# A change to a kernel

A Trainium2 kernel in Tile for eight cores. Each change is traced through the code before it is run; then its result is given, and at the end why.

## The inputs

From the reference program:

~~~python
D_MODEL = 1024
BATCH = 1
SEQ = 256
DEPTH = 1
DEC_BATCH = 1
DEC_SEQ = 1024
PAST_LEN = 128
HEAD_DIM = 64
A_HEADS = 8
A_KV_HEADS = 2
A_WINDOW = 128
B_GROUPS = ((128, 1), (512, 4), (2048, 16))
B_HEADS_PER_GROUP = 4
B_HEADS = B_HEADS_PER_GROUP * len(B_GROUPS)
N_BIAS_HEADS = A_HEADS + B_HEADS
REL_BUCKETS = 32
REL_MAX_DISTANCE = 1024
D_FF = 4 * D_MODEL
A_Q = A_HEADS * HEAD_DIM
A_KV = A_KV_HEADS * HEAD_DIM
B_W = B_HEADS * HEAD_DIM
B_OUT = B_HEADS_PER_GROUP * HEAD_DIM
IN_COLS = A_Q + 2 * A_KV + 3 * B_W + 2 * D_MODEL
RMS_EPS = 1e-6
NEG_INF = -1e30
kernel_name = 'hybrid_gated_window_dilated_encoder'
_drawn_inputs = setup_float32
def setup_float32(seed: int = 0) -> dict:
    key = jax.random.key(0)
    ks = jax.random.split(key, 14)
    def nrm(k, shape, scale):
        return scale * jax.random.normal(k, shape, jnp.float32)
    return {
        'x_prompt': nrm(ks[0], (BATCH, SEQ, D_MODEL), 1.0),
        'x_sample': nrm(ks[1], (DEC_BATCH, DEC_SEQ, D_MODEL), 1.0),
        'rel_bias': nrm(ks[2], (REL_BUCKETS, N_BIAS_HEADS), 0.5),
        'g_mix': 1.0 + nrm(ks[3], (DEPTH, D_MODEL), 0.05),
        'w_in': nrm(ks[4], (DEPTH, D_MODEL, IN_COLS), D_MODEL ** -0.5),
        'b_gate': nrm(ks[5], (DEPTH, 2 * D_MODEL), 0.1),
        'w_branch_a': nrm(ks[6], (DEPTH, A_Q, D_MODEL), A_Q ** -0.5),
        'w_branch_b': nrm(ks[7], (DEPTH, B_OUT, D_MODEL), B_OUT ** -0.5),
        'w_out': nrm(ks[8], (DEPTH, D_MODEL, D_MODEL), D_MODEL ** -0.5),
        'attn_sink': nrm(ks[9], (DEPTH, A_HEADS), 0.5),
        'g_mlp': 1.0 + nrm(ks[10], (DEPTH, D_MODEL), 0.05),
        'w_up': nrm(ks[11], (DEPTH, D_MODEL, D_FF), D_MODEL ** -0.5),
        'w_down': nrm(ks[12], (DEPTH, D_FF, D_MODEL), D_FF ** -0.5),
        'g_final': 1.0 + nrm(ks[13], (D_MODEL,), 0.05),
    }
def setup_float32(seed=0):
    import zlib
    import numpy as np
    out = dict(_drawn_inputs(seed))
    spreads = {}
    factors = {'g_mix': 6.058, 'b_gate': 8.0, 'attn_sink': 8.0, 'g_mlp': 4.64}
    for name, (base, spread) in spreads.items():
        noise = np.random.default_rng([zlib.crc32(name.encode()), seed]).standard_normal(out[name].shape)
        drawn = base * np.exp(spread * noise) if base else spread * noise
        out[name] = __import__('jax').numpy.asarray(drawn.astype(out[name].dtype))
    for name, factor in factors.items():
        out[name] = (out[name] * factor).astype(out[name].dtype)
    return out
def setup_inputs():
    return {k: jnp.asarray(v).astype(jnp.bfloat16) for k, v in setup_float32(0).items()}
~~~

## The kernel

This version passes the check below.

~~~python
import numpy as np
import ml_dtypes
from concourse import mybir
import concourse.bass as bass
from concourse.masks import make_identity
BF = mybir.dt.bfloat16
F16 = mybir.dt.float16
F32 = mybir.dt.float32
ACT = mybir.ActivationFunctionType
ALU = mybir.AluOpType
GROUPS = [list(range(8))]
D = 1024
W = 512
C = 256
NEG = -8.0e30
EPS = 1e-6
def input_shard_spec():
    return {}
def _bucket(rel):
    half, max_exact = 16, 8
    n = np.abs(rel)
    large = max_exact + (np.log(np.maximum(n, 1) / max_exact) / np.log(1024 / max_exact) * (half - max_exact)).astype(np.int32)
    large = np.minimum(large, half - 1)
    return (np.where(rel > 0, half, 0) + np.where(n < max_exact, n, large)).astype(np.int32)
def _lines():
    d = np.arange(W) - C
    out = np.zeros((33, 9, W), np.float32)
    def put(i, steps, valid, scale):
        b = _bucket(steps * scale)
        for x in range(W):
            if valid[x]:
                out[b[x], i, x] = 8.0
            else:
                out[32, i, x] = NEG
    put(0, 2 * d - 1, np.abs(2 * d - 1) <= 64, 1)
    put(1, 2 * d, np.abs(2 * d) <= 64, 1)
    put(2, 2 * d + 1, np.abs(2 * d + 1) <= 64, 1)
    put(3, d, np.abs(d) <= 128, 1)
    put(4, 2 * d, np.abs(2 * d) <= 64, 4)
    put(5, 2 * d + 1, np.abs(2 * d + 1) <= 64, 4)
    put(6, d // 2, (d % 2 == 0) & (np.abs(d // 2) <= 64), 16)
    put(7, d // 2, (d % 2 == 0) & (np.abs(d // 2) <= 64), 4)
    put(8, d // 8, (d % 8 == 0) & (np.abs(d // 8) <= 64), 16)
    return out.reshape(33, 9 * W).astype(ml_dtypes.bfloat16)
LINE_COL = [1, 1, 0, 2, 2, 3, 2, 3]
def kernel(tc, ins, outs):
    nc = tc.nc
    xs_d, xp_d = ins["x_sample"][0], ins["x_prompt"][0]
    w_in, w_a, w_b, w_o = ins["w_in"][0], ins["w_branch_a"][0], ins["w_branch_b"][0], ins["w_out"][0]
    w_up, w_dn = ins["w_up"][0], ins["w_down"][0]
    onehot_d = nc.inline_tensor(_lines(), name="bias_onehot")
    blk = (np.arange(128)[:, None] % 32 == np.arange(128)[None, :] % 32).astype(np.float32)
    blk_d = nc.inline_tensor(blk, name="blk_ones")
    lines_d = nc.dram_tensor("bias_lines", [8, W], BF)
    pid = nc.sync.partition_id()
    pa = nc.scalar.partition_id()
    as_, aj_ = pa % 2, pa // 2
    pg = nc.gpsimd.partition_id()
    from contextlib import ExitStack
    with ExitStack() as st, nc.allow_non_contiguous_dma(reason="small vectors"):
        cst = st.enter_context(tc.sbuf_pool(name="cst", bufs=1))
        wk = st.enter_context(tc.sbuf_pool(name="wk", bufs=1))
        rg = st.enter_context(tc.sbuf_pool(name="rg", bufs=1))
        ps = st.enter_context(tc.psum_pool(name="ps", bufs=1))
        L0 = 81920
        def pmm(*a, **k):
            return tc.keep_in_program_order(nc.tensor.matmul(*a, **k))
        def ptp(*a, **k):
            return tc.keep_in_program_order(nc.tensor.transpose(*a, **k))
        def p_tr(dt=BF):
            return ps.tile([128, 512 if dt == F32 else 1024], dt, name="ptr", tag="tr", bufs=2)
        def p_mm():
            return ps.tile([128, 512], F32, name="pmm", tag="mm", bufs=2)
        def p_s():
            return ps.tile([128, 512], F32, name="pss", tag="s", bufs=2)
        xo1 = cst.tile([128, D], BF, name="xo1")
        xo2 = cst.tile([32, D], BF, name="xo2")
        nc.sync.dma_start(out=xo1[:], in_=xs_d[bass.ds(pid * 128, 128), :])
        nc.sync.dma_start(out=xo2[:], in_=xp_d[bass.ds(pid * 32, 32), :])
        tab = cst.tile([33, 4], BF, name="tab")
        nc.vector.memset(tab[:], 1.0)
        oneh = rg.tile([33, 8 * W], BF, name="oneh", offset=L0 + 40960)
        snk_b = cst.tile([128, 1], BF, name="snk_b")
        vec = cst.tile([8, 128], BF, name="vec")
        vec2 = cst.tile([24, 128], BF, name="vec2")
        vdma = nc.gpsimd.dma_start(out=vec[0:8, :], in_=ins["g_mix"][0].rearrange("(a b) -> a b", b=128))
        ident = cst.tile([128, 128], BF, name="ident")
        make_identity(nc, ident[:])
        for out, in_ in ((tab[0:32, 0:1], ins["rel_bias"][:, bass.ds(pa, 1)]),
                         (tab[0:32, 1:4], ins["rel_bias"][:, bass.ds(aj_ + 8, 3, step=4)]),
                         (oneh[:, 0:2 * W], onehot_d[:, bass.ds((1 - as_) * W, 2 * W)]),
                         (oneh[:, 2 * W:8 * W], onehot_d[:, 3 * W:9 * W])):
            tc.keep_in_program_order(nc.scalar.dma_start(out=out, in_=in_))
        ident16 = cst.tile([128, 128], F16, name="ident16")
        nc.vector.tensor_copy(ident16[:], ident[:])
        ident2 = cst.tile([128, 128], BF, name="ident2")
        nc.vector.tensor_scalar_mul(ident2[:], ident[:], 2.0)
        mhalf = cst.tile([128, 1], F32, name="mhalf")
        nc.vector.memset(mhalf[:], -0.5)
        zer = cst.tile([1, 512], BF, name="zer")
        nc.vector.memset(zer[:], 0.0)
        slots = list(range(10)) + list(range(10)) + list(range(10, 17)) + [0, 1, 2]
        nxt = [0]
        def wchunk():
            n = nxt[0]
            nxt[0] += 1
            return rg.tile([128, 4096], BF, name=f"ch{n}", offset=8192 * slots[n])
        def load(out, in_, after=()):
            d = nc.sync.dma_start(out=out, in_=in_)
            tc.keep_in_program_order(d)
            hold_for(d, after)
            return d
        def hold_for(d, after):
            for e in after:
                tc.add_manual_dep(d.ins, e.ins.name, mybir.DependencyInfo(mybir.DependencyClass.Sync, mybir.DependencyReason.DATA), reason="keep the DMA queue short for the exchange")
        qcols = [(0, 256), (512, 768), (1536, 2304), (1024, 1280), (1792, 2048), (2560, 2816)]
        qch = []
        def load_q(g, after=()):
            t = wchunk()[:].rearrange("p (a k f) -> p a k f", a=2, k=8)
            for i, c0 in enumerate(qcols[g]):
                for h in range(2):
                    load(t[:, i, 4 * h:4 * h + 4, :], w_in[512 * h:512 * h + 512, c0:c0 + 256].rearrange("(k p) f -> p k f", p=128), after)
                qch.append(t[:, i])
        gch = []
        def load_g(g, after=()):
            t = wchunk()[:].rearrange("p (k f) -> p k f", k=8)
            for h in range(4):
                load(t[:, 2 * h:2 * h + 2, :], w_in[256 * h:256 * h + 256, 3072 + 512 * g:3584 + 512 * g].rearrange("(k p) f -> p k f", p=128), after)
            gch.append(t)
        for g in range(4):
            load_q(g)
        hT = cst.tile([128, 8, 160], F16, name="hT")
        pvv = p_tr()
        ptp(pvv[:, 0:8], vec[:], ident[0:8, 0:8])
        gT = cst.tile([128, 8], BF, name="gT")
        nc.vector.tensor_copy(gT[:], pvv[:, 0:8])
        for x, p, c0 in ((xo1, 128, 0), (xo2, 32, 128)):
            junk = wk.tile([128, D], BF, name="junk", tag="junk", bufs=1)
            ss = wk.tile([128, 1], F32, name="ss", tag="ss", bufs=2)
            nc.scalar.activation(junk[0:p], x[:], ACT.Square, accum_out=ss[0:p])
            rs = wk.tile([128, 1], F32, name="rs", tag="rs", bufs=2)
            nc.gpsimd.tensor_scalar(rs[0:p], ss[0:p], EPS * D, None, op0=ALU.add)
            nc.gpsimd.tensor_tensor(out=rs[0:p], in0=rs[0:p], in1=mhalf[0:p], op=ALU.pow)
            xh = rg.tile([128, D], F16, name="xh", tag="xh", bufs=2, offset=L0 + 49152)
            nc.vector.tensor_scalar(xh[0:p], x[:], rs[0:p], 32.0, op0=ALU.mult, op1=ALU.mult)
            for h in range(2):
                pt = p_tr(F16)
                for k in range(4):
                    kk = 4 * h + k
                    ptp(pt[:, p * k:p * k + p], xh[0:p, 128 * kk:128 * kk + 128], ident16[0:p, 0:p])
                nc.vector.tensor_tensor(out=hT[:, 4 * h:4 * h + 4, c0:c0 + p], in0=pt[:, 0:4 * p].rearrange("p (k f) -> p k f", k=4),
                                        in1=gT[:, 4 * h:4 * h + 4].unsqueeze(2).to_broadcast([128, 4, p]), op=ALU.mult)
        for out, in_ in ((vec2[0:8, :], ins["g_mlp"][0].rearrange("(a b) -> a b", b=128)), (vec2[8:24, :], ins["b_gate"][0].rearrange("(a b) -> a b", b=128)),
                         (snk_b[:], ins["attn_sink"][:, bass.ds(pg, 1)].to_broadcast([128, 1]))):
            tc.keep_in_program_order(nc.gpsimd.dma_start(out=out, in_=in_))
        lines = rg.tile([128, 2, W], BF, name="lines", offset=L0 + 53248)
        for t in range(2):
            pl = p_s()
            for c in range(4):
                i = 4 * t + c
                pmm(pl[32 * c:32 * c + 32, :], lhsT=tab[:, LINE_COL[i]:LINE_COL[i] + 1].to_broadcast([33, 32]), rhs=oneh[:, i * W:(i + 1) * W], start=True, stop=True, tile_position=(0, 32 * c))
            nc.vector.tensor_copy(lines[:, t, :], pl[:])
        nc.gpsimd.dma_start(out=lines_d.rearrange("(t c) w -> c t w", c=4), in_=lines[0:128:32])
        def skew(li, f0, nf):
            return bass.AP(tensor=lines_d, offset=li * W + C + f0 - 127, ap=[[1, 128], [1, nf]])
        flip = cst.tile([128, 128], BF, name="flip")
        nc.gpsimd.memset(flip[:], 0.0)
        nc.gpsimd.affine_select(out=flip[:], in_=flip[:], compare_op=ALU.not_equal, fill=1.0, base=-127, pattern=[[1, 128]], channel_multiplier=1)
        gq = nc.gpsimd
        TR = rg.tile([128, 1664], BF, name="TR", offset=L0 + 36864)
        TT = cst.tile([128, 1664], BF, name="TT")
        def multi(li, f0, nl, nf):
            return bass.AP(tensor=lines_d, offset=li * W + C + f0 - 127, ap=[[1, 128], [W, nl], [1, nf]])
        gq.dma_start(out=TR[:, 0:384], in_=skew(2, -128, 384))
        gq.dma_start(out=TR[:, 384:896].rearrange("p (a f) -> p a f", a=2), in_=multi(0, -64, 2, 256))
        gq.dma_start(out=TR[:, 896:1024], in_=skew(4, -1, 128))
        gq.dma_start(out=TR[:, 1024:1280].rearrange("p (a f) -> p a f", a=2), in_=multi(3, 0, 2, 128))
        gq.dma_start(out=TR[:, 1280:1664].rearrange("p (a f) -> p a f", a=3), in_=multi(5, 0, 3, 128))
        TA = TT[:, 0:384]
        T1 = TT[:, 384:896].rearrange("p (a k) -> p k a", a=2)
        T2 = [TT[:, 1024:1280].rearrange("p (a k) -> p a k", a=2), TT[:, 896:1152].rearrange("p (a k) -> p a k", a=2)]
        T3, TP2, TP3 = TT[:, 1280:1408], TT[:, 1408:1536], TT[:, 1536:1664]
        nsink = cst.tile([128, 1], F32, name="nsink")
        nc.vector.tensor_scalar_mul(nsink[:], snk_b[:], -1.0)
        snd1 = rg.tile([128, 8, 480], F16, name="snd1", offset=L0)
        snd2 = rg.tile([128, 8, 240], F16, name="snd2", offset=L0 + 7680)
        r1 = rg.tile([128, 8, 480], F16, name="r1", offset=L0 + 11520)
        r2 = rg.tile([128, 8, 240], F16, name="r2", offset=L0 + 19200)
        def rd(h, out, in_):
            if h == 0:
                return nc.scalar.copy(out, in_)
            return nc.vector.tensor_copy(out, in_)
        def qkv(pc):
            for _ in qkv_steps(pc):
                pass
            return qdone[pc]
        qdone = {}
        def qkv_steps(pc):
            last = qdone[pc] = []
            pq = p_mm()
            for m in range(2):
                if m:
                    yield
                for k in range(8):
                    pmm(pq[:, 160 * m:160 * m + 160], lhsT=qch[pc][:, k, 128 * m:128 * m + 128], rhs=hT[:, k, :], start=(k == 0), stop=(k == 7))
            split = pc in (4, 5, 10, 11)
            for hf in range(2):
                src = pq[64 * hf:64 * hf + 64, 0:320]
                e = hf if split else pc % 2
                if pc < 2:
                    last[:] = [rd(e, snd1[0:64, 4 * pc + hf:4 * pc + hf + 3:2, 0:160], src.rearrange("p (m f) -> p m f", m=2))]
                elif pc == 2:
                    for m in range(2):
                        last[:] = [rd(e, snd1[0:64, 4 * hf:4 * hf + 4, 160 + 160 * m:320 + 160 * m], src[:, 160 * m:160 * m + 160].unsqueeze(1).to_broadcast([64, 4, 160]))]
                elif pc in (4, 5):
                    c = 160 * (pc - 3)
                    for m in range(2):
                        d = 4 * m + 2 * hf
                        last.append(rd(e, snd1[64:128, d:d + 2, c:c + 160], src[:, 160 * m:160 * m + 160].unsqueeze(1).to_broadcast([64, 2, 160])))
                else:
                    if pc == 3:
                        o, c = snd1[64:128], 0
                    else:
                        r0 = 64 * ((pc - 6) % 2)
                        o, c = snd2[r0:r0 + 64], 80 * ((pc - 6) // 2)
                    for m in range(2):
                        d = 4 * m + 2 * hf
                        last.append(rd(e, o[:, d:d + 2, c:c + 80], src[:, 160 * m:160 * m + 160].rearrange("p (i two) -> p two i", two=2)))
        def exchange(dst, src):
            with tc.collective(replica_groups=GROUPS, shared_outs=[dst[:]], sems=1) as cc:
                (rsem,) = cc.sems
                inc = cc.remote_dma_broadcast_einops(dst[:], src[:], remote_sem=rsem, rearrange="R P S F -> S P R F")
                cc.wait_inc(rsem, inc, acquire=[dst[:]])
        nc.gpsimd.memset(snd1[64:128, :, 80:160], 0.0)
        send = cst.tile([128, 8, 160], BF, name="send")
        nc.gpsimd.memset(send[64:128, :, 80:160], 0.0)
        recv = cst.tile([128, 8, 160], BF, name="recv")
        done = [qkv(pc) for pc in range(6)]
        exchange(r1, snd1)
        load_q(4)
        load_q(5, done[4] + done[5])
        done = []
        for pc in range(6, 8):
            qkv(pc)
        pvv = p_tr()
        ptp(pvv[:, 0:24], vec2[:], ident[0:24, 0:24])
        hg = cst.tile([128, 8], F32, name="hg")
        nc.vector.tensor_scalar_mul(hg[:], pvv[:, 0:8], 0.5)
        hb = cst.tile([128, 16], F32, name="hb")
        nc.vector.tensor_scalar_mul(hb[:], pvv[:, 8:24], 0.5)
        for i, (lo, hi) in enumerate(((0, 384), (384, 896), (896, 1280), (1280, 1664))):
            pl = p_s()
            pmm(pl[:, 0:hi - lo], lhsT=flip[:], rhs=TR[:, lo:hi], start=True, stop=True)
            nc.scalar.copy(TT[:, lo:hi], pl[:, 0:hi - lo])
        load_g(0)
        load_g(1)
        QC = rg.tile([128, 768], F16, name="QC", offset=L0 + 23040)
        QK23 = rg.tile([128, 3, 640], F16, name="QK23", offset=L0 + 24576)
        VP = rg.tile([128, 256], F16, name="VP", offset=L0 + 28416)
        VV = rg.tile([128, 10, 128], F16, name="VV", offset=L0 + 28928)
        V23 = rg.tile([128, 5, 128], F16, name="V23", offset=L0 + 31488)
        def prep1():
            nc.vector.tensor_copy(QC[64:128, 0:512].rearrange("p (r f) -> p r f", r=8), r1[64:128, :, 0:64])
            nc.vector.tensor_copy(QC[64:128, 512:640].rearrange("p (r f) -> p r f", r=8), r1[64:128, :, 64:80])
            nc.vector.tensor_copy(QC[0:64, 512:768].rearrange("p (r f) -> p r f", r=8), r1[0:64, :, 128:160])
            nc.vector.tensor_copy(VP[:].rearrange("p (r f) -> p r f", r=8), r1[:, :, 448:480])
            for g in range(3):
                pt = p_tr(F16)
                n = 4 if g < 2 else 2
                for i in range(n):
                    src = r1[:, 4 * g + i, 320:448] if g < 2 else VP[:, 128 * i:128 * i + 128]
                    ptp(pt[:, 128 * i:128 * i + 128], src, ident16[:])
                rd(g % 2, VV[:, 4 * g:4 * g + n, :], pt[:, 0:128 * n].rearrange("p (a f) -> p a f", a=n))
        def prep2():
            v = r2[:].rearrange("p r (c f) -> p c r f", c=3)
            for c in range(3):
                nc.vector.tensor_copy(QK23[:, c, 0:512].rearrange("p (r f) -> p r f", r=8), v[:, c, :, 0:64])
            for c in range(3):
                nc.vector.tensor_copy(QK23[:, c, 512:640].rearrange("p (r f) -> p r f", r=8), v[:, c, :, 64:80])
            pt = p_tr(F16)
            for a in range(5):
                src = QK23[:, 2, a:512:4] if a < 4 else QK23[:, 2, 512:640]
                ptp(pt[:, 128 * a:128 * a + 128], src, ident16[:])
            nc.scalar.copy(V23[:], pt[:, 0:640].rearrange("p (a f) -> p a f", a=5))
        evac_ctr = [0]
        def evac(dst, src):
            evac_ctr[0] += 1
            if evac_ctr[0] % 3 == 0:
                nc.vector.tensor_copy(dst, src)
            else:
                nc.scalar.copy(dst, src)
        def p_transpose(P, nk, dg):
            pt = p_tr(F32)
            for i in range(nk):
                pmm(pt[:, 128 * i:128 * i + 128], lhsT=P[:, 128 * i:128 * i + 128], rhs=dg[:], start=True, stop=True)
            PT = rg.tile([128, 4, 128], BF, name="PT", tag="PT", bufs=4, offset=L0 + 32768)
            evac(PT[:, 0:nk, :], pt[:, 0:128 * nk].rearrange("p (n f) -> p n f", n=nk))
            return PT
        def diag(col):
            dg = wk.tile([128, 128], BF, name="dg", tag="dg", bufs=4)
            nc.vector.tensor_scalar_mul(dg[:], ident[:], col)
            return dg
        oA = ps.tile([128, 512], F32, name="oA", tag="oA", bufs=1)
        oB = ps.tile([128, 512], F32, name="oB", tag="oB", bufs=1)
        stA, stT = {}, {}
        def a_geom(b):
            prompt = b >= 8
            q0, nblk = (b - 8, 2) if prompt else (b, 8)
            lo, hi = max(q0 - 1, 0), min(q0 + 1, nblk - 1)
            nk = hi - lo + 1
            n = 128 * nk
            return prompt, q0, lo, hi, nk, n, 128 * (lo - (q0 - 1))
        def a_s(b):
            prompt, q0, lo, hi, nk, n, f0 = a_geom(b)
            sp = p_s()
            if prompt:
                pmm(sp[:, 0:n], lhsT=QC[0:64, 512 + 128 * q0:640 + 128 * q0], rhs=r1[0:64, :, 288:320], start=True, stop=True)
            else:
                pmm(sp[:, 0:n], lhsT=r1[0:64, b, 0:128], rhs=r1[0:64, lo:hi + 1, 160:288], start=True, stop=True)
            S = rg.tile([128, 512], F32, name="SA", tag="SA", bufs=3, offset=L0 + 36864)
            nc.vector.tensor_copy(S[:, n:n + 1], nsink[:])
            m = wk.tile([128, 1], F32, name="mA", tag="mA", bufs=4)
            nc.vector.tensor_tensor_reduce(out=S[:, 0:n], in0=sp[:, 0:n], in1=TA[:, f0:f0 + n], scale=-0.125, scalar=nsink[:], op0=ALU.add, op1=ALU.min, accum_out=m[:])
            P = rg.tile([128, 512], BF, name="PA", tag="PA", bufs=3, offset=L0 + 43008)
            den = wk.tile([128, 1], F32, name="denA", tag="denA", bufs=4)
            nc.scalar.activation(P[:, 0:n + 1], S[:, 0:n + 1], ACT.Exp, bias=m[:], scale=-1.0, accum_out=den[:])
            nc.vector.reciprocal(den[:], den[:])
            stA[b] = P, diag(den[:])
        def a_t(b):
            nk = a_geom(b)[4]
            P, dg = stA.pop(b)
            stT[b] = p_transpose(P, nk, dg)
        def a_v(b):
            prompt, q0, lo, hi, nk, n, f0 = a_geom(b)
            PT = stT.pop(b)
            o = oB if b // 4 != 1 else oA
            c = 128 * (b % 4)
            for i in range(nk):
                pmm(o[0:64, c:c + 128], lhsT=VV[:, (8 if prompt else 0) + lo + i, 0:64], rhs=PT[:, i, :], start=(i == 0), stop=(i == nk - 1))
            if b == 3 or b == 7:
                nc.vector.tensor_copy(send[0:64, b - 3:b + 1, 0:128], o[0:64, :].rearrange("p (c f) -> p c f", c=4))
        mB = cst.tile([128, 8], F32, name="mB")
        mR0 = cst.tile([128, 4], F32, name="mR0")
        stt = cst.tile([128, 8, 2], BF, name="stt")
        denB = cst.tile([128, 8], F32, name="denB")
        P1 = rg.tile([128, 4, 512], BF, name="P1", offset=L0 + 46080)
        PR = rg.tile([128, 4, 384], BF, name="PR", offset=L0 + 50176)
        def b1_geom(b):
            lo = max(128 * b - 64, 0)
            hi = min(128 * b + 192, 512)
            return lo, hi - lo, lo - (128 * b - 64)
        def s_b1(b):
            lo, n, f0 = b1_geom(b)
            sp = p_s()
            pmm(sp[:, 0:2 * n], lhsT=QC[64:128, 128 * b:128 * b + 128], rhs=r1[64:128, lo // 64:(lo + n) // 64, 160:288], start=True, stop=True)
            S = rg.tile([128, 512], F32, name="SA", tag="SA", bufs=3, offset=L0 + 36864)
            nc.vector.tensor_tensor_reduce(out=S[:, 0:2 * n].rearrange("p (k a) -> p k a", a=2), in0=sp[:, 0:2 * n].rearrange("p (k a) -> p k a", a=2), in1=T1[:, f0:f0 + n, :],
                                           scale=-0.125, scalar=3.0e38, op0=ALU.add, op1=ALU.min, accum_out=mB[:, b:b + 1])
            nc.vector.tensor_copy(stt[:, b, 0:1], mB[:, b:b + 1])
            nc.scalar.activation(P1[:, b, 0:2 * n], S[:, 0:2 * n], ACT.Exp, bias=stt[:, b, 0:1], scale=-1.0, accum_out=denB[:, b:b + 1])
        def s_r(a):
            rho, hi = a % 2, a // 2
            sp = p_s()
            spv = sp[:, 0:256].rearrange("p (a f) -> p a f", a=2)
            kk = QK23[0:64, 1, 0:512].rearrange("p (n c) -> p c n", c=4)[:, rho::2, :]
            pmm(spv, lhsT=QK23[0:64, 0, a:512:4], rhs=kk, start=True, stop=True)
            S = rg.tile([128, 512], F32, name="SA", tag="SA", bufs=3, offset=L0 + 36864)
            nc.vector.tensor_tensor_reduce(out=S[:, 0:256].rearrange("p (a f) -> p a f", a=2), in0=spv, in1=T2[hi], scale=-0.125, scalar=3.0e38,
                                           op0=ALU.add, op1=ALU.min, accum_out=mR0[:, a:a + 1])
            sp = p_s()
            pmm(sp[:, 0:128], lhsT=QK23[64:128, 0, a:512:4], rhs=QK23[64:128, 1, a:512:4], start=True, stop=True)
            nc.vector.tensor_tensor_reduce(out=S[:, 256:384], in0=sp[:, 0:128], in1=T3, scale=-0.125, scalar=mR0[:, a:a + 1],
                                           op0=ALU.add, op1=ALU.min, accum_out=mB[:, 4 + a:5 + a])
            nc.vector.tensor_copy(stt[:, 4 + a, 0:1], mB[:, 4 + a:5 + a])
            nc.scalar.activation(PR[:, a, :], S[:, 0:384], ACT.Exp, bias=stt[:, 4 + a, 0:1], scale=-1.0, accum_out=denB[:, 4 + a:5 + a])
        wB = cst.tile([128, 8], F32, name="wB")
        stJ = []
        def joint1():
            nc.vector.tensor_copy(stt[:, :, 1], denB[:])
            q1, q2 = p_s(), p_s()
            for b in range(4):
                pmm(q1[0:2, 128 * b:128 * b + 128], lhsT=stt[:, b, :], rhs=ident[:], start=True, stop=True)
            for a in range(4):
                pmm(q2[0:2, a:512:4], lhsT=stt[:, 4 + a, :], rhs=ident[:], start=True, stop=True)
            t1 = wk.tile([2, 512], BF, name="mrow", tag="mrow")
            nc.scalar.copy(t1[:], q1[0:2, :])
            t2 = wk.tile([2, 512], BF, name="mrow2", tag="mrow2")
            nc.vector.tensor_copy(t2[:], q2[0:2, :])
            stJ.extend((t1, t2))
        def joint2():
            t1, t2 = stJ
            cb = p_s()
            for b in range(4):
                pmm(cb[:, 2 * b:2 * b + 2], lhsT=t2[:, 128 * b:128 * b + 128], rhs=ident[0:2, 0:2], start=True, stop=True)
            for a in range(4):
                pmm(cb[:, 8 + 2 * a:10 + 2 * a], lhsT=t1[:, a:512:4], rhs=ident[0:2, 0:2], start=True, stop=True)
            cx = wk.tile([128, 8, 2], F32, name="cx", tag="cx")
            nc.vector.tensor_copy(cx[:], cb[:, 0:16].rearrange("p (i c) -> p i c", c=2))
            nM = wk.tile([128, 8], F32, name="nM", tag="nM")
            ex = wk.tile([128, 2, 8], F32, name="ex", tag="ex")
            dn = wk.tile([128, 8], F32, name="dnB", tag="dnB")
            nc.vector.tensor_tensor(out=nM[:], in0=stt[:, :, 0], in1=cx[:, :, 0], op=ALU.min)
            nc.vector.tensor_tensor(out=ex[:, 0, :], in0=nM[:], in1=stt[:, :, 0], op=ALU.subtract)
            nc.vector.tensor_tensor(out=ex[:, 1, :], in0=nM[:], in1=cx[:, :, 0], op=ALU.subtract)
            nc.scalar.activation(ex[:], ex[:], ACT.Exp)
            nc.vector.tensor_tensor(out=nM[:], in0=ex[:, 0, :], in1=denB[:], op=ALU.mult)
            nc.vector.tensor_tensor(out=dn[:], in0=ex[:, 1, :], in1=cx[:, :, 1], op=ALU.mult)
            nc.vector.tensor_tensor(out=dn[:], in0=nM[:], in1=dn[:], op=ALU.add)
            nc.vector.reciprocal(dn[:], dn[:])
            nc.vector.tensor_tensor(out=wB[:], in0=ex[:, 0, :], in1=dn[:], op=ALU.mult)
        def pv_init():
            pmm(oB[64:128, :], lhsT=zer[:, 0:64], rhs=zer[:], start=True, stop=False, skip_group_check=True, tile_position=(0, 64))
        def t_b1(b):
            stT["b", b] = p_transpose(P1[:, b, :], b1_geom(b)[1] // 64, diag(wB[:, b:b + 1]))
        def v_b1(b):
            lo, n, f0 = b1_geom(b)
            PT = stT.pop(("b", b))
            for i in range(n // 64):
                pmm(oB[64:128, 128 * b:128 * b + 128], lhsT=VV[:, lo // 64 + i, 64:128], rhs=PT[:, i, :], start=False, stop=False, skip_group_check=True, tile_position=(0, 64))
        def t_r(a):
            stT["r", a] = p_transpose(PR[:, a, :], 3, diag(wB[:, 4 + a:5 + a]))
        def v_r(a):
            rho, last = a % 2, a == 3
            PT = stT.pop(("r", a))
            vs = [V23[:, rho, 0:64], V23[:, rho + 2, 0:64], V23[:, a, 64:128]]
            for i in range(3):
                pmm(oB[64:128, a:512:4], lhsT=vs[i], rhs=PT[:, i, :], start=False, stop=(last and i == 2), skip_group_check=True, tile_position=(0, 64))
        def fin_b():
            return nc.vector.tensor_copy(send[64:128, :, 0:64], oB[64:128, :].rearrange("p (c f) -> p c f", c=8))
        def p_s_():
            S = rg.tile([128, 512], F32, name="SA", tag="SA", bufs=3, offset=L0 + 36864)
            m1 = wk.tile([128, 3], F32, name="mP", tag="mP")
            sp = p_s()
            pmm(sp[:, 0:256], lhsT=QC[64:128, 512:640], rhs=r1[64:128, :, 288:320], start=True, stop=True)
            nc.vector.tensor_tensor_reduce(out=S[:, 0:256].rearrange("p (k a) -> p k a", a=2), in0=sp[:, 0:256].rearrange("p (k a) -> p k a", a=2), in1=T1[:, 64:192, :], scale=-0.125, scalar=3.0e38,
                                           op0=ALU.add, op1=ALU.min, accum_out=m1[:, 0:1])
            for g, T in ((0, TP2), (1, TP3)):
                sp = p_s()
                r0 = 64 * g
                pmm(sp[:, 0:128], lhsT=QK23[r0:r0 + 64, 0, 512:640], rhs=QK23[r0:r0 + 64, 1, 512:640], start=True, stop=True)
                nc.vector.tensor_tensor_reduce(out=S[:, 256 + 128 * g:384 + 128 * g], in0=sp[:, 0:128], in1=T, scale=-0.125, scalar=m1[:, g:g + 1],
                                               op0=ALU.add, op1=ALU.min, accum_out=m1[:, g + 1:g + 2])
            P = rg.tile([128, 512], BF, name="PA", tag="PA", bufs=3, offset=L0 + 43008)
            den = wk.tile([128, 1], F32, name="denA", tag="denA", bufs=4)
            nc.scalar.activation(P[:], S[:], ACT.Exp, bias=m1[:, 2:3], scale=-1.0, accum_out=den[:])
            nc.vector.reciprocal(den[:], den[:])
            stA["p"] = P, diag(den[:])
        def p_t():
            P, dg = stA.pop("p")
            stT["p"] = p_transpose(P, 4, dg)
        def p_v():
            PT = stT.pop("p")
            vs = [VV[:, 8, 64:128], VV[:, 9, 64:128], V23[:, 4, 0:64], V23[:, 4, 64:128]]
            for i in range(4):
                pmm(oA[64:128, 0:128], lhsT=vs[i], rhs=PT[:, i, :], start=(i == 0), stop=(i == 3), tile_position=(0, 64))
            nc.vector.tensor_copy(send[0:64, :, 128:160], oB[0:64, 0:256].rearrange("p (c f) -> p c f", c=8))
            nc.scalar.copy(send[64:128, :, 64:80], oA[64:128, 0:128].rearrange("p (c f) -> p c f", c=8))
        gt = cst.tile([128, 16, 160], BF, name="gt")
        def gate_steps(m0):
            pg_ = p_mm()
            for i in range(2):
                if i:
                    yield
                m_ = m0 + i
                for k in range(8):
                    pmm(pg_[:, 160 * i:160 * i + 160], lhsT=gch[m_ // 4][:, k, 128 * (m_ % 4):128 * (m_ % 4) + 128],
                                     rhs=hT[:, k, :], start=(k == 0), stop=(k == 7))
            for i in range(2):
                nc.scalar.activation(gt[:, m0 + i, :], pg_[:, 160 * i:160 * i + 160], ACT.Tanh, bias=hb[:, m0 + i:m0 + i + 1], scale=0.5)
        fill = []
        def qkv_fill():
            for pc in range(8, 12):
                yield from qkv_steps(pc)
                yield
            exchange(r2, snd2)
            load_g(2, qdone[10] + qdone[11])
            load_g(3)
            for m in range(0, 16, 2):
                yield from gate_steps(m)
                yield
        filler = qkv_fill()
        def f(n=1):
            for _ in range(n):
                next(filler, None)
        prep1()
        S = [(a_s, 0), (s_b1, 0), (a_s, 1), (s_b1, 1), (a_s, 2), (s_b1, 2), (a_s, 3), (s_b1, 3), (a_s, 4), (a_s, 5), (a_s, 6), (a_s, 7), (a_s, 8), (a_s, 9)]
        todo = []
        for t, (fn, b) in enumerate(S):
            fn(b)
            if fn is a_s:
                todo += [(t + 2, a_t, b), (t + 3, a_v, b)]
            for item in [x for x in todo if x[0] <= t]:
                item[1](item[2])
                todo.remove(item)
            f(1)
        todo = [(fn, b) for _, fn, b in sorted(todo, key=lambda x: x[0])]
        def more(n=1):
            for _ in range(n):
                if todo:
                    fn, b = todo.pop(0)
                    fn(b)
        prep2()
        for a in range(4):
            s_r(a)
            more()
            f()
        p_s_()
        joint1()
        more()
        f(2)
        p_t()
        joint2()
        more(9)
        f(1)
        pv_init()
        p_v()
        f(2)
        t_b1(0)
        t_r(0)
        for i in range(4):
            v_b1(i)
            if i < 3:
                t_b1(i + 1)
            v_r(i)
            if i < 3:
                t_r(i + 1)
        last_evac = fin_b()
        exchange(recv, send)
        f(99)
        wbr0, wbr1 = wchunk(), wchunk()
        brc = []
        for h, t in enumerate((wbr0, wbr1)):
            tv = t[:].rearrange("p (k f) -> p k f", k=4)
            load(tv[0:64], w_a[256 * h:256 * h + 256, :].rearrange("(k p) f -> p k f", p=64))
            if h == 0:
                load(tv[64:128], w_b.rearrange("(k p) f -> p k f", p=64))
            brc.append(tv)
        oc = []
        for h in range(2):
            tv = wchunk()[:].rearrange("p (k f) -> p k f", k=4)
            for q in range(4):
                r0 = 512 * h + 128 * q
                load(tv[:, q, :], w_o[r0:r0 + 128, :], [last_evac] if h == 1 and q == 0 else ())
            oc.append(tv)
        upc, dnc = [], []
        for g in range(8):
            tv = wchunk()[:].rearrange("p (k f) -> p k f", k=8)
            for h in range(4):
                load(tv[:, 2 * h:2 * h + 2, :], w_up[256 * h:256 * h + 256, 512 * g:512 * g + 512].rearrange("(k p) f -> p k f", p=128))
            upc.append(tv)
        gf = cst.tile([128, D], BF, name="gf")
        gfp = cst.tile([128, 256], BF, name="gfp")
        blk1 = cst.tile([128, 128], F32, name="blk1")
        load(gf[:], ins["g_final"][None, :].to_broadcast([128, D]))
        for c in range(4):
            load(gfp[32 * c:32 * c + 32, :], ins["g_final"][None, 256 * c:256 * c + 256].to_broadcast([32, 256]))
        load(blk1[:], blk_d[:, :])
        mg = cst.tile([128, 8, 160], BF, name="mg")
        for m0 in (0, 3, 6):
            nm = min(3, 8 - m0)
            ua, ub = p_mm(), p_s()
            for i in range(nm):
                mt = m0 + i
                oa = ua[:, 160 * i:160 * i + 160]
                ob = ub[:, 160 * i:160 * i + 160]
                ms = slice(128 * mt, 128 * mt + 128)
                for R in range(8):
                    nc.tensor.matmul(oa, lhsT=brc[R // 4][0:64, R % 4, ms], rhs=recv[0:64, R, :], start=(R == 0), stop=(R == 7))
                for par in range(2):
                    for j in range(4):
                        nc.tensor.matmul(ob[:, par:160:2], lhsT=brc[0][64:128, j, ms], rhs=recv[64:128, 2 * j + par, 0:80], start=(j == 0), stop=(j == 3))
            n = 160 * nm
            ta = wk.tile([128, 480], BF, name="ta", tag="ta", bufs=2)
            tb = wk.tile([128, 480], BF, name="tb", tag="tb", bufs=2)
            nc.vector.scalar_tensor_tensor(out=ta[:, :n], in0=gt[:, m0:m0 + nm, :].rearrange("p a f -> p (a f)"), scalar=1.0, in1=ua[:, :n], op0=ALU.add, op1=ALU.mult)
            nc.vector.scalar_tensor_tensor(out=tb[:, :n], in0=gt[:, 8 + m0:8 + m0 + nm, :].rearrange("p a f -> p (a f)"), scalar=1.0, in1=ub[:, :n], op0=ALU.add, op1=ALU.mult)
            nc.vector.tensor_tensor(out=mg[:, m0:m0 + nm, :].rearrange("p a f -> p (a f)"), in0=ta[:, :n], in1=tb[:, :n], op=ALU.add)
        x2g = cst.tile([128, 8, 160], BF, name="x2g")
        x2b = cst.tile([128, 8, 160], BF, name="x2b")
        for m0 in (0, 3, 6):
            nm = min(3, 8 - m0)
            px = p_mm()
            for i in range(nm):
                mt = m0 + i
                ms = slice(128 * mt, 128 * mt + 128)
                o = px[:, 160 * i:160 * i + 160]
                for k in range(8):
                    nc.tensor.matmul(o, lhsT=oc[k // 4][:, k % 4, ms], rhs=mg[:, k, :], start=(k == 0), stop=False)
                nc.tensor.matmul(o[:, 0:128], lhsT=xo1[:, ms], rhs=ident2[:], start=False, stop=False)
                nc.tensor.matmul(o[:, 128:160], lhsT=xo2[:, ms], rhs=ident2[0:32, 0:32], start=False, stop=True)
            for i in range(nm):
                nc.scalar.mul(x2g[:, m0 + i, :], px[:, 160 * i:160 * i + 160], hg[:, m0 + i:m0 + i + 1])
            nc.vector.tensor_scalar_mul(x2b[:, m0:m0 + nm, :].rearrange("p a f -> p (a f)"), px[:, :160 * nm], 0.5)
        xr1 = cst.tile([128, D], BF, name="xr1")
        xr2 = cst.tile([128, 256], BF, name="xr2")
        pt = p_tr()
        for k in range(8):
            nc.tensor.transpose(pt[:, 128 * k:128 * k + 128], x2b[:, k, 0:128], ident[:])
        nc.scalar.copy(xr1[:], pt[:])
        pt = p_tr()
        for k in range(8):
            c = k // 2
            nc.tensor.transpose(pt[32 * c:32 * c + 32, 128 * (k % 2):128 * (k % 2) + 128], x2b[:, k, 128:160], ident[:], tile_position=(0, 32 * c))
        nc.scalar.copy(xr2[:], pt[:, 0:256])
        def rstat(src, n, name, pw, cross):
            junk = wk.tile([128, D], BF, name="junk", tag="junk", bufs=1)
            ss = wk.tile([128, 1], F32, name=name, tag=name)
            nc.scalar.activation(junk[:, :n], src, ACT.Square, accum_out=ss[:])
            r = wk.tile([128, 1], F32, name=name + "r", tag=name + "r")
            if cross:
                pr = ps.tile([128, 512], F32, name="oA", tag="oA", bufs=1)
                nc.tensor.matmul(pr[:, 0:1], lhsT=blk1[:], rhs=ss[:], start=True, stop=True)
                nc.vector.tensor_scalar(r[:], pr[:, 0:1], 1.0 / D, EPS, op0=ALU.mult, op1=ALU.add)
            else:
                nc.vector.tensor_scalar(r[:], ss[:], 1.0 / D, EPS, op0=ALU.mult, op1=ALU.add)
            if pw == -1.0:
                nc.vector.reciprocal(r[:], r[:])
            else:
                nc.gpsimd.tensor_tensor(out=r[:], in0=r[:], in1=mhalf[:], op=ALU.pow)
            return r
        r1 = rstat(xr1[:], D, "s1", -1.0, False)
        r2 = rstat(xr2[:], 256, "s2", -1.0, True)
        for g in range(8):
            tv = wchunk()[:].rearrange("p (k f) -> p k f", k=4)
            for q in range(4):
                r0 = 512 * g + 128 * q
                load(tv[:, q, :], w_dn[r0:r0 + 128, :])
            dnc.append(tv)
        aT = cst.tile([128, 32, 160], BF, name="aT")
        for m0 in range(0, 32, 3):
            nm = min(3, 32 - m0)
            pu = p_mm()
            for i in range(nm):
                mt = m0 + i
                for k in range(8):
                    nc.tensor.matmul(pu[:, 160 * i:160 * i + 160], lhsT=upc[mt // 4][:, k, 128 * (mt % 4):128 * (mt % 4) + 128], rhs=x2g[:, k, :], start=(k == 0), stop=(k == 7))
            n = 160 * nm
            ur = wk.tile([128, 480], BF, name="ur", tag="ur", bufs=2)
            nc.scalar.activation(ur[:, :n], pu[:, :n], ACT.Relu)
            nc.vector.tensor_tensor(out=aT[:, m0:m0 + nm, :].rearrange("p a f -> p (a f)"), in0=ur[:, :n], in1=ur[:, :n], op=ALU.mult)
        pd = [p_s(), p_s()]
        for k in range(32):
            for h in range(2):
                nc.tensor.matmul(pd[h][:], lhsT=aT[:, k, 0:128], rhs=dnc[k // 4][:, k % 4, 512 * h:512 * h + 512], start=(k == 0), stop=(k == 31))
        pd2 = ps.tile([128, 512], F32, name="oB", tag="oB", bufs=1)
        for k in range(32):
            for c in range(4):
                nc.tensor.matmul(pd2[32 * c:32 * c + 32, 0:256], lhsT=aT[:, k, 128:160], rhs=dnc[k // 4][:, k % 4, 256 * c:256 * c + 256], start=(k == 0), stop=(k == 31), tile_position=(0, 32 * c))
        y1f = wk.tile([128, D], F32, name="y1f", tag="y1f")
        for h in range(2):
            nc.vector.scalar_tensor_tensor(out=y1f[:, 512 * h:512 * h + 512], in0=pd[h][:], scalar=r1[:], in1=xr1[:, 512 * h:512 * h + 512], op0=ALU.mult, op1=ALU.add)
        f1 = rstat(y1f[:], D, "s3", -0.5, False)
        y1 = cst.tile([128, D], BF, name="y1")
        nc.vector.scalar_tensor_tensor(out=y1[:], in0=y1f[:], scalar=f1[:], in1=gf[:], op0=ALU.mult, op1=ALU.mult)
        y2f = wk.tile([128, 256], F32, name="y2f", tag="y2f")
        nc.vector.scalar_tensor_tensor(out=y2f[:], in0=pd2[:, 0:256], scalar=r2[:], in1=xr2[:], op0=ALU.mult, op1=ALU.add)
        f2 = rstat(y2f[:], 256, "s4", -0.5, True)
        y2 = cst.tile([128, 256], BF, name="y2")
        nc.vector.scalar_tensor_tensor(out=y2[:], in0=y2f[:], scalar=f2[:], in1=gfp[:], op0=ALU.mult, op1=ALU.mult)
        pieces = [(y1[:, 0:512], 512), (y1[:, 512:1024], 512), (y2[:], 256)]
        op_v = outs[0][0].rearrange("(r p) d -> p r d", p=32)
        for i, (src, n) in enumerate(pieces):
            al = rg.tile([128, 8, n], BF, name=f"ally{i}", offset=8192 * (3 + i))
            with tc.collective(replica_groups=GROUPS, shared_outs=[al[:]], sems=1) as cc:
                (rsem,) = cc.sems
                inc = cc.remote_dma_broadcast_einops(al[:], src, remote_sem=rsem, repeat="R P F -> S P R F")
                cc.wait_inc(rsem, inc, acquire=[al[:]])
            if i < 2:
                nc.sync.dma_start(out=outs[1][0].rearrange("(r p) d -> p r d", p=128)[:, :, 512 * i:512 * i + 512], in_=al[:])
            else:
                for c in range(4):
                    nc.scalar.dma_start(out=op_v[:, :, 256 * c:256 * c + 256], in_=al[32 * c:32 * c + 32])
~~~

## The check

Each version is built for the chip and then run in the instruction-level simulator with its race detector on. The run must end, and the outputs must be finite and agree with the reference within bounds. A version can fail by a data race, a semaphore race, a deadlock, NaN or inf, wrong values, a read of memory that it has not written, or a refusal by the build. The simulator fills memory that was never written with NaN and refuses most reads of bytes that still belong to an earlier tile. Tile gives a tile its slot at its first write; tiles of one tag take their slots in the order in which the code first writes them, while other ready work may be reordered; a deadlock over slots is found when the kernel is built. The race detector takes semaphore waits and drains, with what follows from them, as order. Queue order serves between TensorE's matmuls and transposes, except in the row-tile case below; on another engine it does not order a compute instruction's write after an earlier compute instruction's read, whatever the distance. It also counts as data races, when nothing orders them, two engines on one PSUM bank and 32-partition quadrant, reads included; two matmuls from different row tiles of one tiling mode into one bank and quadrant; and two Pool instructions in which different Q7 cores both read or both write the same 16 partitions, the cores being counted from each operand's start partition. A wait on an engine's compute instruction covers its earlier compute instructions. Most reads of SBUF or PSUM bytes last written under another tensor's name are refused, padding included.

## Change 1, to the kernel above

~~~diff
--- before.py
+++ after.py
@@ -3,6 +3,7 @@
 from concourse import mybir
 import concourse.bass as bass
 from concourse.masks import make_identity
+from concourse.replica_groups import get_cc_xor_peer_info
 BF = mybir.dt.bfloat16
 F16 = mybir.dt.float16
 F32 = mybir.dt.float32
@@ -130,6 +131,9 @@
         for g in range(4):
             load_q(g)
         hT = cst.tile([128, 8, 160], F16, name="hT")
+        for _ in range(12):
+            pz = p_mm()
+            pmm(pz[:, :], lhsT=zer[:, 0:128], rhs=zer[:], start=True, stop=True)
         pvv = p_tr()
         ptp(pvv[:, 0:8], vec[:], ident[0:8, 0:8])
         gT = cst.tile([128, 8], BF, name="gT")
@@ -493,13 +497,14 @@
                 item[1](item[2])
                 todo.remove(item)
             f(1)
+            if t == 12:
+                prep2()
         todo = [(fn, b) for _, fn, b in sorted(todo, key=lambda x: x[0])]
         def more(n=1):
             for _ in range(n):
                 if todo:
                     fn, b = todo.pop(0)
                     fn(b)
-        prep2()
         for a in range(4):
             s_r(a)
             more()
@@ -540,7 +545,7 @@
             tv = wchunk()[:].rearrange("p (k f) -> p k f", k=4)
             for q in range(4):
                 r0 = 512 * h + 128 * q
-                load(tv[:, q, :], w_o[r0:r0 + 128, :], [last_evac] if h == 1 and q == 0 else ())
+                load(tv[:, q, :], w_o[r0:r0 + 128, :])
             oc.append(tv)
         upc, dnc = [], []
         for g in range(8):
@@ -657,16 +662,23 @@
         f2 = rstat(y2f[:], 256, "s4", -0.5, True)
         y2 = cst.tile([128, 256], BF, name="y2")
         nc.vector.scalar_tensor_tensor(out=y2[:], in0=y2f[:], scalar=f2[:], in1=gfp[:], op0=ALU.mult, op1=ALU.mult)
-        pieces = [(y1[:, 0:512], 512), (y1[:, 512:1024], 512), (y2[:], 256)]
-        op_v = outs[0][0].rearrange("(r p) d -> p r d", p=32)
-        for i, (src, n) in enumerate(pieces):
-            al = rg.tile([128, 8, n], BF, name=f"ally{i}", offset=8192 * (3 + i))
-            with tc.collective(replica_groups=GROUPS, shared_outs=[al[:]], sems=1) as cc:
-                (rsem,) = cc.sems
-                inc = cc.remote_dma_broadcast_einops(al[:], src, remote_sem=rsem, repeat="R P F -> S P R F")
-                cc.wait_inc(rsem, inc, acquire=[al[:]])
-            if i < 2:
-                nc.sync.dma_start(out=outs[1][0].rearrange("(r p) d -> p r d", p=128)[:, :, 512 * i:512 * i + 512], in_=al[:])
-            else:
-                for c in range(4):
-                    nc.scalar.dma_start(out=op_v[:, :, 256 * c:256 * c + 256], in_=al[32 * c:32 * c + 32])
+        ally1 = rg.tile([128, 8, D], BF, name="ally1", offset=8192 * 3)
+        ally2 = rg.tile([128, 8, 256], BF, name="ally2", offset=8192 * 5)
+        def route(arm, r):
+            info = get_cc_xor_peer_info(arm.logical - arm.logical % 8 + r, r, node_id_4=arm.node_id_4)
+            return info.peer_pid, info.peer_routing_id, info.peer_dma_mask
+        with tc.collective(replica_groups=GROUPS, shared_outs=[ally1[:], ally2[:]], sems=2) as cc:
+            for al, y, sem in ((ally1, y1, cc.sems[0]), (ally2, y2, cc.sems[1])):
+                q_ = nc.sync
+                for arm in tc.SwitchCoreId([mybir.EngineType.Pool, mybir.EngineType.SP]):
+                    r = arm.logical % 8
+                    to, rid, mask = route(arm, r)
+                    cc.remote_dma(al[:, r, :], y[:], remote_sem=sem, pid=to, routing_id=rid, dma_engine_mask=mask)
+                    if r == 0:
+                        cc.wait_inc(sem, sum(route(arm, q)[2].bit_count() for q in range(8)), acquire=[al[:]])
+                        if al is ally1:
+                            q_.dma_start(out=outs[1][0].rearrange("(r p) d -> p r d", p=128), in_=al[:])
+                        else:
+                            op_v = outs[0][0].rearrange("(r p) d -> p r d", p=32)
+                            for c in range(4):
+                                q_.dma_start(out=op_v[:, :, 256 * c:256 * c + 256], in_=al[32 * c:32 * c + 32])
~~~

### Trace

1. The diff, hunk by hunk.
- Import of `get_cc_xor_peer_info`: Python only.
- Twelve `pz = p_mm()` tiles (tag `mm`, bufs 2, one bank each), each written by one matmul from `zer`.
- `prep2()` moves from after the S loop to the end of trip t == 12. It touches `r2`, `QK23`, `V23` and one `tr` tile.
- The `last_evac` dependency leaves the load of the second `w_o` chunk.
- The tail: three broadcasts into `ally0..2` become one collective with two semaphores, `ally1` [128, 8, 1024] and `ally2` [128, 8, 256], per-core arms, one `remote_dma` per arm and tensor, and the output DMAs only where `r == 0`.

2. The warm-up matmuls, operands. `zer` is [1, 512] BF, written by `nc.vector.memset(zer[:], 0.0)` well before. `lhsT=zer[:, 0:128]` gives K=1, M=128; `rhs=zer[:]` gives N=512. The output is 512 fp32 columns, which is 2 KiB, the one-bank limit that the Trainium skill's page on PSUM states. Each has `start=True`, so each overwrites. The operands are legal, and `zer` is written under that name.

3. The warm-up matmuls, slots. The tag `mm` has 2 banks: trips 0, 2, ... 10 take one bank, trips 1, 3, ... 11 the other. Nothing reads a `pz`, so a slot's release hangs only on the matmul that wrote it, earlier on the same queue. Trip 2 follows trip 0, and trip 11 follows trip 9. Then `qkv(0)` takes the next `mm` tile with its own `start=(k == 0)`. Could the first `qkv` matmul race with `pz`? Both are TensorE. The operands of both start at partition 0, so no two row tiles of one tiling mode meet, and queue order serves. No other engine touches the banks then. Can this block? `pmm` keeps program order, and the only outside wait is the memset, which waits on nothing from TensorE. Bank total: tr 2, mm 2, s 2, oA, oB = 8, unchanged.

4. `prep2()` at t == 12: is the r2 exchange emitted before it? The filler has two yields per `pc`: one inside `qkv_steps` at m == 1, one after. `f(1)` runs once per trip. Call 1 (t=0) is the first half of pc 8 and call 2 its rest; calls 3 to 8 (t=2..7) cover pc 9, 10, 11. Call 9 (t=8) resumes after the last yield, emits `exchange(r2, snd2)`, `load_g(2)` and `load_g(3)`, then the first half of `gate_steps(0)`. At t=12, call 13 is the first half of `gate_steps(4)`, and then `prep2()` runs. The exchange precedes it by four trips, so its reads of `r2` follow `cc.wait_inc(rsem, inc, acquire=[dst[:]])`.

5. Does the moved `prep2` write bytes that something still uses? Offsets from L0: `QK23` 24576 + 3840 = 28416; `VP` to 28928; `VV` to 31488; `V23` 1280 bytes to 32768; `PT` starts at 32768. `r2` is 19200 to 23040, and `QC` starts at 23040. `TR` starts at 36864, `oneh` at 40960, `xh` at 49152. No earlier tile of the S loop shares the two ranges. Weight chunks in slots 10 to 16 come only after `f(99)`. No overlap with live data.

6. Can `prep2` inside the loop deadlock? Its `ptp` calls wait for `QK23`, which waits for `r2`, which needs `snd2` from all eight cores. The `qkv` matmuls that fill `snd2` stand earlier in TensorE's program order, at calls 1 to 8. The pending half of `gate_steps(4)` holds one `mm` bank, and `prep2` uses none. It takes one `tr` slot, evacuated by `nc.scalar.copy(V23[:], ...)`. Transposes in flight at t=12: `a_t(6)` was emitted at t=12 (a_s(6) at t=10), with its evacuation right behind. So the `tr` slots turn over in code order. The remaining trip, `a_s(9)`, uses `s`, `SA` and `PA`, none of which `prep2` needs. `s_r(0)` reads `QK23` after the loop, still after `prep2`. No cycle.

7. The removed dependency. `hold_for(d, after)` gave the reason "keep the DMA queue short for the exchange". Did it also guard bytes? The load goes to chunk 13, slot 3, whose earlier tile is chunk 3 (pc 6 and 7). Those matmuls are ordered against the new tile by the tile release, not by `last_evac`. Only timing depended on it.

8. The tail, space. `ally1` sits at 24576 with 16384 bytes, to 40960; `ally2` at 40960 with 4096. The old tiles covered 24576 to 45056. Slots 3, 4, 5 last held chunks 13, 14, 15: `oc[1]`, `upc[0]`, `upc[1]`. The last readers are TensorE matmuls that precede `y1` in data flow on this core. A remote core must not write here sooner. `shared_outs=[ally1[:], ally2[:]]` declares both tiles as the earlier form did, so the readiness handshake covers both.

9. The tail, routing. `route(arm, r)` asks for the peer of core base + r with xor r, and (base + r) ^ r = base. Core 0 sends to itself (xor 0), core 3 to core 0, core 7 to core 0. Destinations `al[:, r, :]` are eight disjoint [128, 1024] or [128, 256] slices; sources `y1` and `y2` match in shape. All eight are written before core 0 reads.

10. The tail, counts. Core 0 waits for `sum(route(arm, q)[2].bit_count() for q in range(8))`, one unit per DMA engine in each sender's mask. Each sender q uses that very mask, since `route` depends on q and the group base. The increment rule of `remote_dma` itself is not printed, so equality rests on one per engine. `cc.sems[0]` serves `ally1` and `cc.sems[1]` serves `ally2`, so `y2` arrivals cannot fill the `y1` wait. The wait asks for the full sum, the only value that shows all data landed, in line with the Trainium skill's DMA page on semaphore counts.

11. The tail, order inside core 0. The output DMA is on `nc.sync`, and the arm names Pool and SP as its engines. The DMA reads `al[:]`, which `wait_inc` acquires, so Tile sees a dependency from the wait to the DMA. The second switch sends `y2` after the first; can it stall others? Cores 1 to 7 do not wait on `ally1`; core 0's wait needs only the eight `y1` sends, its own included, which precede any need of `ally2`. No circular wait.

12. Outputs on cores 1 to 7 are no longer written. The earlier form wrote the whole output on every core. Whether the comparison reads one core or all is not printed. The arms write both complete outputs on core 0: 8 × 128 = 1024 sample rows, and 8 × 32 = 256 prompt rows in four column blocks, the same layout as before.

13. Weighing. The warm-up, the moved `prep2` and the dropped dependency hold on the printed lines. The riskiest access is core 0's DMA of `ally1` after seven remote writes, closed by `cc.wait_inc(sem, sum(...), acquire=[al[:]])`. Residual doubt lies in the unprinted increment rule and in outputs left unwritten away from core 0. The forecast is a pass.

Verdict before the run: it passes the check (chance of passing: 73 in 100).

### Result

The version passed the check.

## Why change 1 passed

A near version read memory that it had not written, or went out of bounds:

~~~text
concourse.bass_interp.WorkerFailure: Worker process crashed during simulation: 4 (exit code 1), 5 (exit code 1)
Worker 4 raised RuntimeError: Attempt to read data for sbuf tensor ally2_2109 (id: 223) accessed memory that's potentially conflicting with
- ch15_1223 (line 108, id: 165)
(The other workers' errors are in this exception's `raised`, and on stderr.)
~~~

From that version to this one:

~~~diff
--- before.py
+++ after.py
@@ -670,5 +670,6 @@
         with tc.collective(replica_groups=GROUPS, shared_outs=[ally1[:], ally2[:]], sems=2) as cc:
             for al, y, sem in ((ally1, y1, cc.sems[0]), (ally2, y2, cc.sems[1])):
-                for arm in tc.SwitchCoreId([mybir.EngineType.Pool]):
+                q_ = nc.sync
+                for arm in tc.SwitchCoreId([mybir.EngineType.Pool, mybir.EngineType.SP]):
                     r = arm.logical % 8
                     to, rid, mask = route(arm, r)
@@ -676,8 +677,8 @@
                     if r == 0:
                         cc.wait_inc(sem, sum(route(arm, q)[2].bit_count() for q in range(8)), acquire=[al[:]])
-                if al is ally1:
-                    nc.sync.dma_start(out=outs[1][0].rearrange("(r p) d -> p r d", p=128), in_=al[:])
-                else:
-                    op_v = outs[0][0].rearrange("(r p) d -> p r d", p=32)
-                    for c in range(4):
-                        nc.scalar.dma_start(out=op_v[:, :, 256 * c:256 * c + 256], in_=al[32 * c:32 * c + 32])
+                        if al is ally1:
+                            q_.dma_start(out=outs[1][0].rearrange("(r p) d -> p r d", p=128), in_=al[:])
+                        else:
+                            op_v = outs[0][0].rearrange("(r p) d -> p r d", p=32)
+                            for c in range(4):
+                                q_.dma_start(out=op_v[:, :, 256 * c:256 * c + 256], in_=al[32 * c:32 * c + 32])
~~~

The place where it could most easily have broken is the read of `ally1` and `ally2` on a core that received nothing. Every `cc.remote_dma(al[:, r, :], y[:], ...)` is aimed at the peer from `route(arm, r)`, so (as the `r == 0` wait implies) only core 0 is filled. In the starting kernel `remote_dma_broadcast_einops` filled `al` on all eight cores, so every core could store it.

This version keeps both stores under `if r == 0:`, after `cc.wait_inc(sem, sum(...), acquire=[al[:]])`. The stores read `al`, so they wait for that arm's count.

The near version had them after the join, on every core. A settled rule of the tools explains why no wait stopped them: `wait_inc`, as called here, only declares a count, and the join pads the other arms up to it, so cores 1 to 7 passed without any data. Worker 4 then read `ally2`, at 8192 × 5 = 40960. `slots[15]` is 5, so those bytes still belonged to `ch15`, which is `upc[1]`; that is the pair in the message. The reading instruction is likely one of the `nc.scalar.dma_start` stores, since the message names no instruction. Worker 5's error is not printed. The refusal of an earlier tile's bytes is the check's stated rule. Naming `mybir.EngineType.SP` in the switch goes with issuing from `nc.sync` inside the arm.

On a chip. No chip run of this version is shown, and a pass in the simulator leaves that open.

The trace in hindsight. The forecast was right. Steps 9 to 12 decided it: they put all eight slices and both stores on core 0, behind the acquire. They never asked what a store outside the arm would read on cores 1 to 7, so the main risk was closed only by implication.

Step 6 is false in "The remaining trip, a_s(9), uses `s`, `SA` and `PA`, none of which `prep2` needs". Trip 13 also runs `a_t(7)`, queued at 11 + 2, which takes the `tr` tag that `prep2` uses, and `a_v(6)`, queued at 10 + 3. It is also false in placing all the `qkv` matmuls that fill `snd2` "at calls 1 to 8": those of `pc` 6 and 7 fill it too, from `for pc in range(6, 8)` before the loop, which is earlier still.

Step 13's "after seven remote writes" counts only the other cores' sends; eight `remote_dma` sends fill `ally1`, core 0's own included.

Step 10's increment rule was a guess, and step 12 left open which cores' outputs are compared; the pass settles both for this check.

To carry over. When a broadcast to all cores becomes sends to one core, check that every later read of the receive buffer sits in that core's arm: a padded count after the join does not mean data arrived there.
